# Rotary-key projection moved out of the split-weight product stream into its own column-packed fp32 path beside the first gate

A Trainium2 kernel in Tile, reviewed for correctness before it was run.

## The reference

~~~python
import jax, jax.numpy as jnp
from jax import lax
import numpy as np
D_MODEL = 1024
BATCH = 1
SEQ = 512
DEPTH = 1
DEC_BATCH = 8
DEC_SEQ = 16
PAST_LEN = 512
CHUNK = 64
Q_BLOCK = 128
N_HEADS = D_MODEL // 128
QK_NOPE = 64
QK_ROPE = 32
V_DIM = 64
KV_LORA = D_MODEL // 4
Q_LORA = 3 * KV_LORA
CONV_CH = D_MODEL // 2
CONV_W = 31
D_FF = 4 * D_MODEL
PLE_DIM = 256
ROPE_THETA = 10000.0
RMS_EPS = 1e-6
LN_EPS = 1e-5
SM_SCALE = (QK_NOPE + QK_ROPE) ** -0.5
NEG_INF = -1e30
OFF_KV = Q_LORA
OFF_KR = OFF_KV + KV_LORA
OFF_CONV = OFF_KR + QK_ROPE
OFF_GATE = OFF_CONV + 2 * CONV_CH
IN_W = OFF_GATE + 2 * D_MODEL
kernel_name = 'mla_conformer_parallel_stream_encoder_step'
def rmsnorm(x, g):
    xf = x.astype(jnp.float32)
    y = xf * lax.rsqrt(jnp.mean(xf * xf, axis=-1, keepdims=True) + RMS_EPS)
    return (y * g.astype(jnp.float32)).astype(x.dtype)
def layernorm(x, g, b):
    xf = x.astype(jnp.float32)
    mu = jnp.mean(xf, axis=-1, keepdims=True)
    xc = xf - mu
    y = xc * lax.rsqrt(jnp.mean(xc * xc, axis=-1, keepdims=True) + LN_EPS)
    return (y * g.astype(jnp.float32) + b.astype(jnp.float32)).astype(x.dtype)
def rope(x, pos):
    half = x.shape[-1] // 2
    inv = ROPE_THETA ** (-jnp.arange(half, dtype=jnp.float32) / half)
    ang = pos.astype(jnp.float32)[:, None] * inv[None, :]
    cos = jnp.cos(ang)[:, None, :]
    sin = jnp.sin(ang)[:, None, :]
    x1 = x[..., :half].astype(jnp.float32)
    x2 = x[..., half:].astype(jnp.float32)
    out = jnp.concatenate([x1 * cos - x2 * sin, x2 * cos + x1 * sin], axis=-1)
    return out.astype(x.dtype)
def attend(q_lat, q_rope, lat, kr, q_pos, k_pos):
    s = (jnp.einsum('bqhc,bkc->bhqk', q_lat, lat)
         + jnp.einsum('bqhr,bkr->bhqk', q_rope, kr)).astype(jnp.float32) * SM_SCALE
    mask = (k_pos // CHUNK)[None, :] <= (q_pos // CHUNK)[:, None]
    s = jnp.where(mask, s, NEG_INF)
    p = jax.nn.softmax(s, axis=-1).astype(lat.dtype)
    return jnp.einsum('bhqk,bkc->bqhc', p, lat)
def blocked_attend(q_lat, q_rope, lat, kr, q_pos, k_pos):
    B, T, H, C = q_lat.shape
    if T <= Q_BLOCK or T % Q_BLOCK != 0:
        return attend(q_lat, q_rope, lat, kr, q_pos, k_pos)
    nb = T // Q_BLOCK
    ql = q_lat.reshape(B, nb, Q_BLOCK, H, C).transpose(1, 0, 2, 3, 4)
    qr = q_rope.reshape(B, nb, Q_BLOCK, H, QK_ROPE).transpose(1, 0, 2, 3, 4)
    qp = q_pos.reshape(nb, Q_BLOCK)
    out = lax.map(lambda a: attend(a[0], a[1], lat, kr, a[2], k_pos), (ql, qr, qp))
    return out.transpose(1, 0, 2, 3, 4).reshape(B, T, H, C)
def encoder_layer(x, p_emb, q_pos, cache_lat, cache_kr, cache_cv,
                  norm_mix_g, w_in, q_norm_g, w_uq, kv_norm_g, w_uk, w_uv, w_attn_out,
                  conv_w, conv_b, conv_ln_g, conv_ln_b, w_conv_out, w_out,
                  norm_ffn_g, w_ff_up, w_ff_down, ple_norm_g, w_ple_gate, w_ple_proj):
    B, T, _ = x.shape
    h = rmsnorm(x, norm_mix_g)
    z = h @ w_in
    c_q = z[..., :OFF_KV]
    c_kv = z[..., OFF_KV:OFF_KR]
    k_r = z[..., OFF_KR:OFF_CONV]
    u2 = z[..., OFF_CONV:OFF_GATE]
    g = z[..., OFF_GATE:]
    q = jnp.einsum('bsc,chd->bshd', rmsnorm(c_q, q_norm_g), w_uq)
    q_nope = q[..., :QK_NOPE]
    q_rope = rope(q[..., QK_NOPE:], q_pos)
    q_lat = jnp.einsum('bshd,chd->bshc', q_nope, w_uk)
    latent = rmsnorm(c_kv, kv_norm_g)
    k_rope = rope(k_r[:, :, None, :], q_pos)[:, :, 0, :]
    if cache_lat is None:
        lat_all, kr_all, k_pos = latent, k_rope, q_pos
        u_hist = jnp.zeros((B, CONV_W - 1, CONV_CH), x.dtype)
    else:
        lat_all = jnp.concatenate([cache_lat, latent], axis=1)
        kr_all = jnp.concatenate([cache_kr, k_rope], axis=1)
        k_pos = jnp.arange(cache_lat.shape[1] + T)
        u_hist = cache_cv
    o_lat = blocked_attend(q_lat, q_rope, lat_all, kr_all, q_pos, k_pos)
    o = jnp.einsum('bshc,chd->bshd', o_lat, w_uv).reshape(B, T, N_HEADS * V_DIM)
    attn_branch = o @ w_attn_out
    u = u2[..., :CONV_CH] * jax.nn.sigmoid(u2[..., CONV_CH:])
    u_ext = jnp.concatenate([u_hist, u], axis=1)
    dw = lax.conv_general_dilated(u_ext, conv_w[:, None, :], (1,), 'VALID',
                                  dimension_numbers=('NWC', 'WIO', 'NWC'),
                                  feature_group_count=CONV_CH) + conv_b
    conv_branch = jax.nn.silu(layernorm(dw, conv_ln_g, conv_ln_b)) @ w_conv_out
    gate_a = jax.nn.sigmoid(g[..., :D_MODEL])
    gate_c = jax.nn.sigmoid(g[..., D_MODEL:])
    x = x + (gate_a * attn_branch + gate_c * conv_branch) @ w_out
    x = x + jnp.square(jax.nn.relu(rmsnorm(x, norm_ffn_g) @ w_ff_up)) @ w_ff_down
    x = x + jax.nn.sigmoid(rmsnorm(x, ple_norm_g) @ w_ple_gate) * (p_emb @ w_ple_proj)
    return x, latent, k_rope, u_ext[:, -(CONV_W - 1):]
def setup_inputs(seed: int = 0) -> dict:
    key = jax.random.key(seed)
    ks = jax.random.split(key, 32)
    f32 = jnp.float32
    L = DEPTH
    def nrm(k, shape, scale):
        return jax.random.normal(k, shape, f32) * scale
    def gain(k, n):
        return 1.0 + 0.1 * jax.random.normal(k, (L, n), f32)
    return {
        'x_prompt': nrm(ks[0], (BATCH, SEQ, D_MODEL), 1.0),
        'x_sample': nrm(ks[1], (DEC_BATCH, DEC_SEQ, D_MODEL), 1.0),
        'p_prompt': nrm(ks[2], (L, BATCH, SEQ, PLE_DIM), 1.0),
        'p_sample': nrm(ks[3], (L, DEC_BATCH, DEC_SEQ, PLE_DIM), 1.0),
        'cache_kv_latent': nrm(ks[4], (L, DEC_BATCH, PAST_LEN, KV_LORA), 1.0),
        'cache_k_rope': nrm(ks[5], (L, DEC_BATCH, PAST_LEN, QK_ROPE), 1.0),
        'cache_conv': nrm(ks[6], (L, DEC_BATCH, CONV_W - 1, CONV_CH), 0.5),
        'norm_mix_g': gain(ks[7], D_MODEL),
        'w_in': nrm(ks[8], (L, D_MODEL, IN_W), D_MODEL ** -0.5),
        'q_norm_g': gain(ks[9], Q_LORA),
        'w_uq': nrm(ks[10], (L, Q_LORA, N_HEADS, QK_NOPE + QK_ROPE), Q_LORA ** -0.5),
        'kv_norm_g': gain(ks[11], KV_LORA),
        'w_uk': nrm(ks[12], (L, KV_LORA, N_HEADS, QK_NOPE), KV_LORA ** -0.5),
        'w_uv': nrm(ks[13], (L, KV_LORA, N_HEADS, V_DIM), KV_LORA ** -0.5),
        'w_attn_out': nrm(ks[14], (L, N_HEADS * V_DIM, D_MODEL), (N_HEADS * V_DIM) ** -0.5),
        'conv_w': nrm(ks[15], (L, CONV_W, CONV_CH), CONV_W ** -0.5),
        'conv_b': nrm(ks[16], (L, CONV_CH), 0.01),
        'conv_ln_g': gain(ks[17], CONV_CH),
        'conv_ln_b': nrm(ks[18], (L, CONV_CH), 0.01),
        'w_conv_out': nrm(ks[19], (L, CONV_CH, D_MODEL), CONV_CH ** -0.5),
        'w_out': nrm(ks[20], (L, D_MODEL, D_MODEL), D_MODEL ** -0.5),
        'norm_ffn_g': gain(ks[21], D_MODEL),
        'w_ff_up': nrm(ks[22], (L, D_MODEL, D_FF), D_MODEL ** -0.5),
        'w_ff_down': nrm(ks[23], (L, D_FF, D_MODEL), D_FF ** -0.5),
        'ple_norm_g': gain(ks[24], D_MODEL),
        'w_ple_gate': nrm(ks[25], (L, D_MODEL, D_MODEL), D_MODEL ** -0.5),
        'w_ple_proj': nrm(ks[26], (L, PLE_DIM, D_MODEL), PLE_DIM ** -0.5),
        'final_norm_g': 1.0 + 0.1 * jax.random.normal(ks[27], (D_MODEL,), f32),
    }
def reference(x_prompt, x_sample, p_prompt, p_sample, cache_kv_latent, cache_k_rope, cache_conv,
              norm_mix_g, w_in, q_norm_g, w_uq, kv_norm_g, w_uk, w_uv, w_attn_out,
              conv_w, conv_b, conv_ln_g, conv_ln_b, w_conv_out, w_out,
              norm_ffn_g, w_ff_up, w_ff_down, ple_norm_g, w_ple_gate, w_ple_proj, final_norm_g):
    t_prompt = x_prompt.shape[1]
    t_sample = x_sample.shape[1]
    past = cache_kv_latent.shape[2]
    pos_p = jnp.arange(t_prompt)
    pos_s = past + jnp.arange(t_sample)
    xp, xs = x_prompt, x_sample
    lat_p, kr_p, cv_p, lat_s, kr_s, cv_s = [], [], [], [], [], []
    for i in range(DEPTH):
        lw = (norm_mix_g[i], w_in[i], q_norm_g[i], w_uq[i], kv_norm_g[i], w_uk[i], w_uv[i],
              w_attn_out[i], conv_w[i], conv_b[i], conv_ln_g[i], conv_ln_b[i], w_conv_out[i],
              w_out[i], norm_ffn_g[i], w_ff_up[i], w_ff_down[i], ple_norm_g[i], w_ple_gate[i],
              w_ple_proj[i])
        xp, a, b, c = encoder_layer(xp, p_prompt[i], pos_p, None, None, None, *lw)
        lat_p.append(a)
        kr_p.append(b)
        cv_p.append(c)
        xs, a, b, c = encoder_layer(xs, p_sample[i], pos_s, cache_kv_latent[i], cache_k_rope[i],
                                    cache_conv[i], *lw)
        lat_s.append(a)
        kr_s.append(b)
        cv_s.append(c)
    y_prompt = rmsnorm(xp, final_norm_g)
    y_sample = rmsnorm(xs, final_norm_g)
    return (y_prompt, y_sample, jnp.stack(lat_p), jnp.stack(kr_p), jnp.stack(cv_p),
            jnp.stack(lat_s), jnp.stack(kr_s), jnp.stack(cv_s))
_drawn_inputs = setup_inputs
def setup_inputs(seed=0):
    import zlib
    import numpy as np
    out = dict(_drawn_inputs(seed))
    spreads = {}
    factors = {'cache_k_rope': 2.779,
     'q_norm_g': 8.0,
     'conv_b': 8.0,
     'conv_ln_b': 8.0,
     'ple_norm_g': 4.638}
    for name, (base, spread) in spreads.items():
        noise = np.random.default_rng([zlib.crc32(name.encode()), seed]).standard_normal(out[name].shape)
        drawn = base * np.exp(spread * noise) if base else spread * noise
        out[name] = __import__('jax').numpy.asarray(drawn.astype(out[name].dtype))
    for name, factor in factors.items():
        out[name] = (out[name] * factor).astype(out[name].dtype)
    return out
~~~

## The kernel before

This version passed the check below.

Parts that the change does not touch are left out, as marked.

~~~python
from contextlib import ExitStack
import concourse.bass as bass
import concourse.tile as tile
from concourse import mybir
from concourse.masks import make_identity
from concourse._compat import with_exitstack
F32 = mybir.dt.float32
F32R = mybir.dt.float32r
AF = mybir.ActivationFunctionType
ALU = mybir.AluOpType
AX = mybir.AxisListType
P = 128
D = 1024
NP_ = 512
NB = 8
NQ = 16
NS = NB * NQ
T = NP_ + NS
HT = T // 2
NT = T // P
H = 8
DN = 64
DR = 32
HALF = DR // 2
C = 256
QL = 768
CC = 512
W = 31
HIST = W - 1
FF = 4096
PLE = 256
EPS = 1e-6
LN_EPS = 1e-5
SM_SCALE = 96 ** -0.5
NEG = -1e30
NT_RING = 9
SPLIT = 5
SO_LAG = 2.0
QR_TAPS = (4, 1)
GLU_TAPS = (0, 0, 3, 5, 5, 4)
CQ_TAPS, QN_TAPS, GATE_TAPS = (0, 0, 3, 4, 4, 4), (0, 1, 2, 4), 5
POOL_SLABS = [f"w_gate_{i}" for i in range(8)] + ["w_q_4", "w_q_5"]
FFN_SLOPE, FFN_WAIT = 0.01, 0.2
POOL_LOW = (0, 1, 2, 3)
POOL_ROWS = 0
LOCK = 0.7
SA_TAPS = 0
EXP_AT, QB = 2, "s"
KV_TAPS, KR_TAPS = 4, 2
CSQ = "DVE2"
PSCALE = "DVE2"
NORM = ("DVE2", "DVE2", "ACT")
XSUM = bass.MemoryType.PSUM
VLOW = "POOL"
COMB = "DVE2"
MERGE = "DVE2"
SQ = ("M", "M", "M", "A")
SQ2, START, SQ3 = "POOL", "POOL", "POOL"
UP_S = ("POOL", "POOL", "POOL", "DVE2")
DN_S = ("POOL", "POOL", "POOL", "POOL")
DN_T = ("POOL", "DVE2", "POOL", "POOL")
UP_PS = (1, 0)
DN_PS = (1, 1, 1, 1)
VB = 3
UP_LOW = ()
LOW_T = ("B22",)
FAST = (0, 1, 2, 3, 4, 5, 6)
W_GROUP, K_UNIT, WAIT, SLOPE = 11.5, 9.0, 0.25, 0.003
VALUES_COST = 0.8
G_MIX, G_Q, G_KV, G_FFN, G_PLE, G_FIN = 0, 8, 14, 16, 24, 32
LN_G, LN_B, CB, NCOLS = 40, 44, 48, 52
class Slots:
    def __init__(self, pool, prefix, n, cols):
        self.pool, self.prefix, self.cols = pool, prefix, cols
        self.free_ = [f"{prefix}{i}" for i in range(n)]
        self.tag = {}
    def get(self, shape, name, dt=F32):
        tag = self.free_.pop(0)
        t = self.pool.tile(shape, dt, tag=tag, name=name)
        self.tag[id(t)] = (tag, t)
        return t
    def free(self, *ts):
        for t in ts:
            self.free_.append(self.tag.pop(id(t))[0])
class Plan:
    def __init__(self, slope, wait):
        self.slope, self.wait = slope, wait
        self.ops, self.port, self.pools, self.held = [], [], {}, {}
    def op(self, eng, cost, fn, deps, key, get="", put=""):
        if eng == "DVE2":
            eng, port = "DVE", True
        else:
            port = eng == "POOL"
        self.port.append(port and LOCK > 0)
        self.ops.append((eng, cost, fn, [d if isinstance(d, tuple) else (d, self.wait) for d in deps], key, get, put))
        return len(self.ops) - 1
    def new(self, kind, pool, shape, name):
        tag = self.pools[kind].pop(0)
        t = pool.tile(shape, F32, tag=tag, name=name)
# ... lines 100 to 105 left out
    def run(self):
        ops = self.ops
        free, begin, end = {}, {}, {}
        room = {k: [0.0] * len(v) for k, v in self.pools.items()}
        users = [[] for _ in ops]
# ... lines 111 to 115 left out
        while able:
            best = None
            for i, t in able.items():
                eng, _, _, _, key, get, _ = ops[i]
                t = max(t, free.get(eng, 0.0), free.get("port", 0.0) if self.port[i] else 0.0)
                for k in get:
                    n = get.count(k)
# ... lines 123 to 131 left out
            begin[i], end[i] = t, t + cost
            free[eng] = t + cost
            if self.port[i]:
                free["port"] = t + LOCK * cost
            for k in put:
                room[k].append(t + cost)
# ... lines 138 to 144 left out
def encoder_step_kernel(ctx: ExitStack, tc: tile.TileContext, a: dict, o: dict):
    nc = tc.nc
    cpool = ctx.enter_context(tc.tile_pool(name="cpool", bufs=1))
    qpool = ctx.enter_context(tc.tile_pool(name="qpool", bufs=1))
    wraw = ctx.enter_context(tc.tile_pool(name="wraw", bufs=3))
    wspl = ctx.enter_context(tc.tile_pool(name="wspl", bufs=3))
    tpool = ctx.enter_context(tc.tile_pool(name="tpool", bufs=NT_RING))
    spool = ctx.enter_context(tc.tile_pool(name="spool", bufs=10))
    psum = {}
    def psum_phase(kind):
        if psum:
            psum["ctx"].close()
        psum["ctx"] = ExitStack()
        psum["pool"] = psum["ctx"].enter_context(
            tc.tile_pool(
                name=f"ps_{kind}", bufs={"wide": 4, "conv": 3}.get(kind, 1), space=bass.MemoryType.PSUM, reuse_waits="tile"
            )
        )
    psum_phase("wide")
    ctx.callback(lambda: psum["ctx"].close())
    Q = Slots(qpool, "q", 14, 2560)
    R = Slots(cpool, "r", 2, 640)
    def tmp(shape, name, dt=F32):
        return tpool.tile(shape, dt, tag="t", name=name)
    def mm_ps(name):
        return psum["pool"].tile([P, 2, 512], F32, tag="mm", name=name)
    def halves(ps, m=P):
        return ps[:m, :, :HT]
    def v2(ap):
        return ap.rearrange("p (s n) -> p s n", s=2)
    vec = cpool.tile([P, NCOLS], F32, name="vec")
    nc.scalar.dma_start(vec, a["vec"])
    ident = cpool.tile([P, P], F32, name="ident")
    make_identity(nc, ident)
    ones = cpool.tile([P, P], F32, name="ones")
    nc.gpsimd.memset(ones, 1.0)
    cols_ = cpool.tile([P, 16], F32, name="cols")
    pw = cols_[:, :4]
    nc.gpsimd.memset(pw[:, 0:1], -0.5)
    nc.gpsimd.memset(pw[:, 1:2], -1.0)
    def col(base, i):
        return vec[:, base + i : base + i + 1]
    jobs = []
    def slabs(name, n, cols):
        for i in range(n):
            jobs.append((a[name][i], cols, f"{name}_{i}"))
    slabs("w_glu", 8, 1024)
    slabs("w_kv", 2, 1024)
    slabs("w_kr", 1, 512)
    slabs("w_cq", 6, 1024)
    slabs("w_q", 6, 768)
    slabs("w_gate", 16, 1024)
    slabs("w_conv_out", 4, 1024)
    slabs("w_ukv", 2, 1024)
    jobs += [(a["w_ukT"][i], 1024, f"w_ukT_{i}") for i in range(2)]
    for b in range(NB):
        jobs += [(a[f"cache_{n}"][b], 1024, f"cache_{n}_{b}") for n in "TV"]
    slabs("w_attn_out", 4, 1024)
    slabs("w_out", 8, 1024)
    def up_jobs(n):
        return [(a["w_up"][2 * n + i], 1024, f"up_{2 * n + i}") for i in range(2)] if n < 16 else []
    jobs += up_jobs(0) + up_jobs(1)
    for c in range(8):
        jobs += up_jobs(2 * c + 2) + up_jobs(2 * c + 3)
        jobs += [(a["w_down"][4 * c + j], 1024, f"down_{c}_{j}") for j in range(4)]
    jobs.append((a["w_pp"][0], 1024, "pp_0"))
    for m in range(8):
        if m == SPLIT - 1:
            jobs.append((a["w_pp"][1], 1024, "pp_1"))
        jobs.append((a["w_pg"][m], 1024, f"pg_{m}"))
    ready = []
    pos = [0]
    raws = []
    def fetch():
        if pos[0] < len(jobs):
            src, cols, nm = jobs[pos[0]]
            pos[0] += 1
            raw = wraw.tile([P, 1024], F32, tag="raw", name=f"raw_{nm}")
            nc.sync.dma_start(raw[: src.shape[0], :cols], src)
            raws.append((raw, cols, nm))
    def prep():
        if not raws:
            fetch()
        if not raws:
            return
        raw, cols, nm = raws.pop(0)
        if nm.startswith("w_ukT"):
            ready.append((raw, None))
            fetch()
            return
        hi = wspl.tile([P, 1056], F32R, tag="hi", name=f"hi_{nm}")
        lo = wspl.tile([P, 1056], F32R, tag="lo", name=f"lo_{nm}")
        if nm.startswith("cache_T"):
            hv, lv = (t.rearrange("p (c n) -> p c n", c=2)[:, :, :512] for t in (hi, lo))
            rv = raw.rearrange("p (c n) -> p c n", c=2)
        else:
            hv, lv, rv = hi[:, :cols], lo[:, :cols], raw[:, :cols]
        nc.scalar.activation(hv, rv, AF.Identity)
        def low(eng=nc.gpsimd if nm in POOL_SLABS else nc.vector):
# ... lines 244 to 249 left out
    def flush():
        while lows:
            lows.pop(0)[1]()
    def slab(ahead=3):
        while len(ready) < ahead and (raws or pos[0] < len(jobs)):
            prep()
# ... lines 256 to 259 left out
    ctx.enter_context(tc.manual_schedule())
    queues = {"after": [], "start": []}
    def run_due(which):
        q = queues[which]
# ... lines 264 to 267 left out
        for _, fn in due:
            fn()
    def after(n, fn):
        queues["after"].append([n, fn])
    def start(n, fn):
        queues["start"].append([n, fn])
    def mms(ps, ws, xs, m=P, first=True, last=True):
        n = len(ws)
        for k, ((wh, wl), (xh, xl)) in enumerate(zip(ws, xs)):
# ... lines 277 to 280 left out
            ):
                for s in range(2):
                    nc.tensor.matmul(ps[:m, s, :HT], w_, x_[:, s * HT : (s + 1) * HT], start=st_, stop=sp)
    def product(name, ws, xs, m=P, ntaps=0):
        run_due("start")
        taps(ntaps)
        flush()
        ps = mm_ps(name)
        mms(ps, ws, xs, m)
        run_due("after")
        return ps
    def blocks(sl, idx, m=P):
        hi, lo = sl
        return [(hi[:, i * m : (i + 1) * m], lo[:, i * m : (i + 1) * m]) for i in idx]
# ... lines 295 to 320 left out
    def colsum(src, name):
        ps = mm_ps(name)
        for s in range(2):
            nc.tensor.matmul(ps[:, s, :HT], ones, src[:, s * HT : (s + 1) * HT], start=True, stop=True)
        return ps
    def tok_sum(src, name):
        ps = mm_ps(name)[:, 0, :NT]
        for t in range(NT):
            nc.tensor.matmul(ps[:, t : t + 1], src[:, t * P : (t + 1) * P], ones[:, 0:1], start=True, stop=True)
        return ps
    def small(name):
        return spool.tile([P, NT], F32, tag="st", name=name)
    def rstd(ssum, width, eps, name, which=0, out=None):
        ps = tok_sum(ssum, f"ps_{name}")
        r = small(name) if out is None else out
        nc.vector.tensor_scalar(out=r, in0=ps, scalar1=1.0 / width, scalar2=eps, op0=ALU.mult, op1=ALU.add)
        nc.gpsimd.tensor_tensor(out=r, in0=r, in1=pw[:, which : which + 1].to_broadcast([P, NT]), op=ALU.pow)
        return r
    def diag(r, name):
        dg = tmp([P, T], f"dg_{name}")
        nc.vector.tensor_tensor(
            out=dg.rearrange("p (t n) -> p t n", t=NT),
            in0=ident[:, None, :].to_broadcast([P, NT, P]),
            in1=r[:, :, None].to_broadcast([P, NT, P]),
            op=ALU.mult,
        )
        return dg
    def row(out, dg, name):
        ps = colsum(dg, f"psb_{name}")
        nc.scalar.activation(v2(out), halves(ps), AF.Copy)
    def sqsum(acc, src, first, name):
        if first:
            nc.scalar.activation(acc, src, AF.Square)
        else:
            sq = tmp([P, T], name)
            nc.scalar.activation(sq, src, AF.Square)
            nc.gpsimd.tensor_tensor(out=acc, in0=acc, in1=sq, op=ALU.add)
    def sqsum_ps(acc, ps, first, name):
        if first:
            nc.scalar.activation(v2(acc), halves(ps), AF.Square)
        else:
            sq = tmp([P, T], name)
            nc.scalar.activation(v2(sq), halves(ps), AF.Square)
            nc.gpsimd.tensor_tensor(out=acc, in0=acc, in1=sq, op=ALU.add)
    def big(name):
        t = [[Q.get([P, 4, T], f"{name}{p}{i}", F32R) for i in range(2)] for p in "hl"]
        return t, [(t[0][k // 4][:, k % 4, :], t[1][k // 4][:, k % 4, :]) for k in range(8)]
    def drop(t):
        for p in t:
            Q.free(*p)
    keep = Q.get([P, 2560], "keep")
    cos = keep[:, : 2 * T].rearrange("p (i n) -> p i n", i=2)
    latn = keep[:, 1280:1536]
    latS = keep[:, 1536:1792].rearrange("p (c n) -> p c n", c=2)
    KR = keep[:96, 1792:2432]
    cw = keep[:, 2432 : 2432 + 4 * W]
    uP = Q.get([P, 4, HIST + NP_], "uP")
    uS = Q.get([P, 4, NB, HIST + NQ], "uS")
# ... lines 379 to 381 left out
    def conv_ops():
        for ct in range(1, 4):
            ps = psum["pool"].tile([P, 2, 512], F32, tag="cv", name=f"cv{ct}", bufs=1)
# ... lines 385 to 403 left out
    def conv_ops0():
        for j in range(W):
            wj = cw[:, j : j + 1]
            t = acc[:, 0, :] if j == 0 else tmp([P, T], f"tap{j}")
            bias = col(CB, 0) if j == 0 else 0.0
            nc.scalar.activation(t[:, :NP_], uP[:, 0, j : j + NP_], AF.Identity, bias=bias, scale=wj)
# ... lines 410 to 425 left out
    nc.scalar.activation(pw[:, 2:3], pw[:, 0:1], AF.Sigmoid)
    hT_t, hT = big("hT")
    r1 = R.get([P, T], "r1")
    r1c, r1sq = cols_[:, 4 : 4 + NT], cols_[:, 10 : 10 + NT]
    ssum_x = tmp([P, T], "ssum_x")
    def glu_out(ct, psa, psb):
        ga = tmp([P, T], f"ga{ct}")
        nc.vector.tensor_tensor(out=v2(ga), in0=halves(psa), in1=v2(r1), op=ALU.mult)
        gb = tmp([P, T], f"gb{ct}")
        nc.vector.tensor_tensor(out=v2(gb), in0=halves(psb), in1=v2(r1), op=ALU.mult)
        nc.scalar.activation(gb, gb, AF.Sigmoid)
        nc.gpsimd.tensor_tensor(out=uP[:, ct, HIST:], in0=ga[:, :NP_], in1=gb[:, :NP_], op=ALU.mult)
# ... lines 438 to 444 left out
    for i in range(2):
        t = [wraw.tile([P, 1024], F32, tag="raw", name=f"raw_first{i}")]
        t += [wspl.tile([P, 1056], F32R, tag=g, name=f"{g}_first{i}") for g in ("hi", "lo")]
        first.append((*t, jobs[i][0]))
    pos[0] = 2
    cuts = {0: (0, 128), 1: (128, 512), 3: (512, 1024)}
    xt = [tmp([P, T], f"xt{k}") for k in range(4)]
    def first_loads(k):
        if k > 3:
            xt.append(tmp([P, T], f"xt{k}"))
        nc.sync.dma_start(xt[k], a["xT"][k * P : (k + 1) * P, :])
        for raw, _, _, src in first if k in cuts else ():
            c0, c1 = cuts[k]
            nc.sync.dma_start(raw[:, c0:c1], src[:, c0:c1])
    for k in range(4):
        first_loads(k)
    psa, psb = mm_ps("glu_a0"), mm_ps("glu_b0")
    for _ in range(8):
        nc.tensor.matmul(psa[:, 0, :P], ones, ones, start=True, stop=True)
    wts = [blocks(f[1:3], range(8)) for f in first]
    for k in range(8):
        nc.scalar.activation(hT[k][0], xt[k], AF.Identity, scale=col(G_MIX, k))
        if k in cuts:
            c0, c1 = cuts[k]
            for raw, hi, _, _ in first:
                nc.scalar.activation(hi[:, c0:c1], raw[:, c0:c1], AF.Identity)
        nc.vector.scalar_tensor_tensor(
            out=hT[k][1], in0=xt[k], scalar=col(G_MIX, k), in1=hT[k][0].bitcast(F32), op0=ALU.mult, op1=ALU.subtract
        )
        if k in cuts:
            for raw, hi, lo, _ in first:
                nc.vector.tensor_tensor(
                    out=lo[:, c0:c1], in0=raw[:, c0:c1], in1=hi[:, c0:c1].bitcast(F32), op=ALU.subtract
                )
        if XSUM == "POOL":
            if k % 2 == 0:
                sqsum(ssum_x, xt[k], k == 0, f"sqx{k}")
            else:
                sq = tmp([P, T], f"sqx{k}")
                nc.vector.tensor_tensor(out=sq, in0=xt[k], in1=xt[k], op=ALU.mult)
                nc.gpsimd.tensor_tensor(out=ssum_x, in0=ssum_x, in1=sq, op=ALU.add)
        elif k == 0:
            sum_ps = mm_ps("sum_x")
            nc.scalar.activation(halves(sum_ps), v2(xt[k]), AF.Square)
        else:
            sq = tmp([P, T], f"sqx{k}")
            nc.scalar.activation(sq, xt[k], AF.Square)
            nc.vector.tensor_tensor(
                out=v2(ssum_x) if k == 7 else halves(sum_ps), in0=halves(sum_ps), in1=v2(sq), op=ALU.add
            )
        for ps, w_ in zip((psa, psb), wts):
            mms(ps, w_[k : k + 1], hT[k : k + 1], first=k == 0, last=k == 7)
        if k + 4 < 8:
            first_loads(k + 4)
        if k in (3, 5):
            fetch()
    nc.gpsimd.memset(uP[:, :, 0:HIST], 0.0)
    psa1 = mm_ps("glu_a1")
    wa = blocks(slab(), range(8))
    flush()
    nc.sync.dma_start(uS, a["conv_hist"])
    nc.sync.dma_start(cw, a["conv_w"])
    mms(psa1, wa[:4], hT[:4], last=False)
    rstd(ssum_x, D, EPS, "r1", out=r1c)
    dg = diag(r1c, "r1")
    mms(psa1, wa[4:7], hT[4:7], first=False, last=False)
    row(r1, dg, "r1")
    mms(psa1, wa[7:], hT[7:], first=False)
    nc.vector.tensor_tensor(out=r1sq, in0=r1c, in1=r1c, op=ALU.mult)
    glu_out(0, psa, psb)
    for ct in range(1, 4):
        if ct > 1:
            if ct == 2:
                psum_phase("conv")
            psa1 = product(f"glu_a{ct}", blocks(slab(), range(8)), hT, ntaps=GLU_TAPS[2 * ct - 2])
        psb1 = product(f"glu_b{ct}", blocks(slab(), range(8)), hT, ntaps=GLU_TAPS[2 * ct - 1])
        glu_out(ct, psa1, psb1)
    start(2, lambda: nc.sync.dma_start(o["conv_p"], uP[:, :, NP_:]))
    start(2, lambda: nc.sync.dma_start(o["conv_s"], uS[:, :, :, NQ:]))
    kv = Q.get([P, 4, T], "kv")
    nc.sync.dma_start(cos, a["rope"])
    latHL = Q.get([P, 2, 2, NP_], "latHL", F32R)
    ssum_kv = tmp([P, T], "ssum_kv")
    for m in range(2):
        ps = product(f"kv{m}", blocks(slab(), range(8)), hT, ntaps=KV_TAPS)
        nc.scalar.activation(v2(kv[:, m, :]), halves(ps), AF.Copy)
        sqsum(ssum_kv, kv[:, m, :], m == 0, f"sqkv{m}")
    def joint_rstd(ssum, width, name, scale, rc, rsq):
        ps = tok_sum(ssum, f"ps_{name}")
        r = small(name)
        nc.vector.scalar_tensor_tensor(out=r, in0=ps, scalar=1.0 / width, in1=rsq, op0=ALU.mult, op1=ALU.mult)
        nc.vector.tensor_scalar(out=r, in0=r, scalar1=EPS, scalar2=None, op0=ALU.add)
        nc.gpsimd.tensor_tensor(out=r, in0=r, in1=pw[:, 0:1].to_broadcast([P, NT]), op=ALU.pow)
        nc.vector.scalar_tensor_tensor(out=r, in0=r, scalar=scale, in1=rc, op0=ALU.mult, op1=ALU.mult)
        return r
    def chain(out, ssum, width, name, scale, then):
        def a1():
            r = joint_rstd(ssum, width, name, scale, r1c, r1sq)
            start(1, lambda: a2(r))
        def a2(r):
            dg = diag(r, name)
            after(1, lambda: a3(dg))
        def a3(dg):
            row(out(), dg, name)
            then()
        after(1, a1)
    rkv = []
    def rkv_row():
        rkv.append(tmp([P, T], "rkv"))
        return rkv[0]
    def kv_norm():
        def lat_out():
            for m in range(2):
                nc.vector.scalar_tensor_tensor(
                    out=kv[:, 2 + m, :], in0=kv[:, m, :], scalar=col(G_KV, m), in1=rkv[0], op0=ALU.mult, op1=ALU.mult
                )
            split(latHL[:, 0], latHL[:, 1], kv[:, 2:4, :NP_])
            nc.gpsimd.tensor_copy(latS, kv[:, 2:4, NP_:])
            after(1, lat_new)
        start(1, lat_out)
    def lat_new():
        ps = mm_ps("latnew")[:, 0, :]
        for m in range(2):
            nc.tensor.transpose(ps[:, m * P : (m + 1) * P], kv[:, 2 + m, NP_:], ident)
            nc.sync.dma_start(o["lat"][m * P : (m + 1) * P, :], kv[:, 2 + m, :])
        nc.scalar.activation(latn, ps[:, :C], AF.Copy)
        Q.free(kv)
    chain(rkv_row, ssum_kv, C, "rkv", 1.0, kv_norm)
    snk = keep[:DR, 1792:2432]
    nc.sync.dma_start(snk, a["rope_k"])
    ps = product("kr", blocks(slab(), range(8), 64), hT, 64, ntaps=KR_TAPS)
    kra = tmp([P, T], "kra")
    krb = tmp([P, T], "krb")
    nc.vector.tensor_tensor(out=v2(kra[:DR]), in0=ps[:DR, :, :HT], in1=v2(r1[:DR]), op=ALU.mult)
    nc.vector.tensor_tensor(out=v2(krb[:DR]), in0=ps[DR : 2 * DR, :, :HT], in1=v2(r1[DR : 2 * DR]), op=ALU.mult)
    nc.gpsimd.tensor_tensor(out=kra[:DR], in0=kra[:DR], in1=cos[:DR, 0, :], op=ALU.mult)
    nc.vector.tensor_tensor(out=krb[:DR], in0=krb[:DR], in1=snk, op=ALU.mult)
    def kr_sum():
        nc.vector.tensor_tensor(out=kra[:DR], in0=kra[:DR], in1=krb[:DR], op=ALU.add)
        start(1, kr_out)
    def kr_out():
        nc.sync.dma_start(o["kr"], kra[:DR])
        nc.sync.dma_start(KR[64:96, :], kra[:DR])
    start(1, kr_sum)
    def rope_pair(xa, xb, n, name, out):
        cs, sn = cos[:n, 0, :], cos[:n, 1, :]
        o1 = tmp([P, T], f"o1_{name}")
        o2 = tmp([P, T], f"o2_{name}")
        nc.gpsimd.tensor_tensor(out=o1[:n], in0=xa, in1=cs, op=ALU.mult)
        nc.gpsimd.tensor_tensor(out=o2[:n], in0=xb, in1=cs, op=ALU.mult)
        t1 = tmp([P, T], f"t1_{name}")
        t2 = tmp([P, T], f"t2_{name}")
        nc.vector.tensor_tensor(out=t1[:n], in0=xb, in1=sn, op=ALU.mult)
        nc.vector.tensor_tensor(out=t2[:n], in0=xa, in1=sn, op=ALU.mult)
        def fin():
            nc.vector.tensor_tensor(out=o1[:n], in0=o1[:n], in1=t1[:n], op=ALU.subtract)
            nc.vector.tensor_tensor(out=o2[:n], in0=o2[:n], in1=t2[:n], op=ALU.add)
            start(1, lambda: out(o1, o2))
        start(1, fin)
    cqA = [Q.get([P, 4, T], f"cq{i}", F32R) for i in range(3)]
    cq = [(cqA[0][:, k, :], cqA[1][:, k, :]) for k in range(4)] + [
        (cqA[2][:, k, :], cqA[2][:, 2 + k, :]) for k in range(2)
    ]
    cbc = R.get([P, T], "cbc")
    ssum_cq = tmp([P, T], "ssum_cq")
    for m in range(6):
        ps = product(f"cq{m}", blocks(slab(), range(8)), hT, ntaps=CQ_TAPS[m])
        split(v2(cq[m][0]), v2(cq[m][1]), halves(ps), col(G_Q, m))
        sqsum_ps(ssum_cq, ps, m == 0, f"sqcq{m}")
    chain(lambda: cbc, ssum_cq, QL, "cbc", SM_SCALE, lambda: None)
    qT = [Q.get([96, 4, T], f"qT{i}") for i in range(2)]
    xr = []
    for m in range(2):
        ps = product(f"qr{m}", blocks(slab(), range(6)), cq, ntaps=QR_TAPS[m])
        xr.append(tmp([P, T], f"qr{m}"))
        nc.scalar.activation(v2(xr[m]), halves(ps), AF.Copy)
    def qr_out(o1, o2):
        for i, ot in enumerate((o1, o2)):
            for h in range(H):
                nc.sync.dma_start(
                    qT[h // 4][64 + i * HALF : 64 + (i + 1) * HALF, h % 4, :], ot[h * HALF : (h + 1) * HALF]
                )
    def rope_queries():
        for i in range(2):
            engines[CSQ].tensor_tensor(out=cos[:, i, :], in0=cos[:, i, :], in1=cbc, op=ALU.mult)
        rope_pair(xr[0], xr[1], P, "q", qr_out)
    start(1, rope_queries)
    for m in range(4):
        ps = product(f"qn{m}", blocks(slab(), range(6)), cq, ntaps=QN_TAPS[m])
        for j in range(2):
            h = 2 * m + j
            nc.vector.tensor_tensor(
                out=v2(qT[h // 4][:DN, h % 4, :]),
                in0=ps[j * DN : (j + 1) * DN, :, :HT],
                in1=v2(cbc[j * DN : (j + 1) * DN]),
                op=ALU.mult,
            )
    Q.free(*cqA)
    R.free(cbc)
    def gate(name, ntaps):
        t, ap = [], []
        for m in range(8):
            ps = product(f"{name}{m}", blocks(slab(), range(8)), hT, ntaps=ntaps if name == "sc" or m == 0 else 0)
            if m % 4 == 0:
                t.append(Q.get([P, 4, T], f"{name}{m // 4}"))
            ap.append(t[-1][:, m % 4, :])
            g_ = tmp([P, T], f"{name}r{m}")
            nc.vector.tensor_tensor(out=v2(g_), in0=halves(ps), in1=v2(r1), op=ALU.mult)
            nc.scalar.activation(ap[m], g_, AF.Sigmoid)
        return t, ap
    sc_t, sc = gate("sc", GATE_TAPS)
    def conv_end():
        taps(4 * W)
        Q.free(uP, uS)
        start(1, ln_sum)
    swT = []
    def ln_sum():
        s1, s2 = tmp([P, T], "lnsum"), tmp([P, T], "lnsum2")
        nc.gpsimd.tensor_tensor(out=s1, in0=acc[:, 0, :], in1=acc[:, 1, :], op=ALU.add)
        nc.vector.tensor_tensor(out=s2, in0=acc[:, 2, :], in1=acc[:, 3, :], op=ALU.add)
        nc.vector.tensor_tensor(out=s1, in0=s1, in1=s2, op=ALU.add)
        after(1, lambda: ln_mean(s1))
    def ln_mean(s1):
        ps = colsum(s1, "ps_mu")
        mu = tmp([P, T], "mu")
        nc.scalar.activation(v2(mu), halves(ps), AF.Copy, scale=1.0 / CC)
        start(1, lambda: ln_center(mu))
    def ln_center(mu):
        ssum = tmp([P, T], "ssum_ln")
        for ct in range(4):
            nc.vector.tensor_tensor(out=acc[:, ct, :], in0=acc[:, ct, :], in1=mu, op=ALU.subtract)
            sqsum(ssum, acc[:, ct, :], ct == 0, f"sqln{ct}")
        after(2, lambda: ln_stat(ssum))
    def ln_stat(ssum):
        r = rstd(ssum, CC, LN_EPS, "rln")
        start(1, lambda: ln_diag(r))
    def ln_diag(r):
        dg = diag(r, "rln")
        after(1, lambda: ln_row(dg))
    def ln_row(dg):
        rln = tmp([P, T], "rln")
        row(rln, dg, "rln")
        start(1, lambda: ln_norm(rln))
    def ln_norm(rln):
        for ct in range(4):
            nc.vector.tensor_tensor(out=acc[:, ct, :], in0=acc[:, ct, :], in1=rln, op=ALU.mult)
        sg = [tmp([P, T], f"sg{ct}") for ct in range(4)]
        for ct in range(4):
            nc.scalar.activation(sg[ct], acc[:, ct, :], AF.Sigmoid, bias=col(LN_B, ct), scale=col(LN_G, ct))
            nc.gpsimd.tensor_scalar(
                out=acc[:, ct, :],
                in0=acc[:, ct, :],
                scalar1=col(LN_G, ct),
                scalar2=col(LN_B, ct),
                op0=ALU.mult,
                op1=ALU.add,
            )
        start(1, lambda: ln_swish(sg))
    def ln_swish(sg):
        for ct in range(4):
            nc.vector.tensor_tensor(out=sg[ct], in0=sg[ct], in1=acc[:, ct, :], op=ALU.mult)
        Q.free(acc)
        def fin():
            swT.extend(Q.get([P, 4, T], f"sw{i}", F32R) for i in range(2))
# ... lines 709 to 716 left out
    drop(hT_t)
    R.free(r1)
    passes = ((0, 0), (0, 1), (1, 0))
    kTs = [Q.get([P, 2560], f"kT{i}") for i in range(2)]
# ... lines 721 to 728 left out
    def key_load(b):
        for r in range(3):
            nc.sync.dma_start(krs[b % 2][32 * r : 32 * (r + 1), :], a["cache_krT"][b])
    def qrs_split(g):
        src = qT[g][64:96, :, NP_:].rearrange("p h (b q) -> p b h q", b=NB)
# ... lines 734 to 737 left out
    def loads():
        nc.sync.dma_start(wuv, a["w_uv"])
        for g in range(2):
            for i in range(4):
                nc.sync.dma_start(kT[g][64:96, i, :], KR[64:96, :NP_])
        for b in range(2):
            key_load(b)
    after(2, loads)
    after(3, lambda: qrs_split(0))
    after(4, lambda: qrs_split(1))
    sw = [(swT[0][:, k, :], swT[1][:, k, :]) for k in range(4)]
    for j in range(4):
        sl = slab()
        if j == EXP_AT:
            nc.scalar.activation(pw[:, 2:3], pw[:, 0:1], AF.Exp)
        for i in range(2):
            m = 2 * j + i
            ps = product(f"co{m}", blocks(sl, range(4 * i, 4 * i + 4)), sw)
            nc.vector.tensor_tensor(out=v2(sc[m]), in0=halves(ps), in1=v2(sc[m]), op=ALU.mult)
    assert not any(queues.values())
    Q.free(*swT)
    vTs = Q.get([P, 2560], "vT")
    vT = vTs[:, :2048].rearrange("p (t n) -> p t n", t=4)
# ... lines 761 to 767 left out
    NK = 512 + NQ
    HK = NK // 2
# ... lines 770 to 859 left out
    def krn_hi():
        for r in range(3):
            nc.scalar.activation(krn[32 * r : 32 * (r + 1), :], KR[64:96, NP_:], AF.Identity)
    def krn_raw():
        bx["t"] = ring("krn32")
        nc.vector.tensor_copy(bx["t"][32:64, :NS], KR[64:96, NP_:])
    def krn_lo():
        nc.vector.tensor_tensor(
# ... lines 868 to 905 left out
    def group(b):
# ... lines 907 to 924 left out
        def scores():
            kt = [t.rearrange("p (c n) -> p c n", c=2) for t in keys["t"]]
            parts = [(qhl[:, i, ct, :], kt[j][:, ct, :]) for ct in range(2) for i, j in passes]
            parts.append((qrs[:, b].rearrange("p h q -> p (h q)"), ks))
            s["ps"] = bank("s", f"ss{b}", 2)
            for i, ps in enumerate(s["ps"]):
                for n_, (w_, x_) in enumerate(parts):
                    nc.tensor.matmul(
                        ps[:, :HK],
                        w_,
                        x_[:, i * HK : (i + 1) * HK],
                        start=n_ == 0,
                        stop=n_ == len(parts) - 1,
                    )
        def maxima():
# ... lines 940 to 944 left out
        def exps():
            s["p"] = ring(f"p{b}")
            for i, ps in enumerate(s["ps"]):
                row_exp(s["p"][:, i * HK : (i + 1) * HK], ps[:, :HK], s["nm"][:, 0:1], s["rs"][:, i : i + 1])
        def turn():
            for k in range(4):
                nc.tensor.transpose(s["ps"][0][:, k * P : (k + 1) * P], s["p"][:, k * P : (k + 1) * P], ident)
            nc.tensor.transpose(s["ps"][1][:NQ, :P], s["p"][:, 512:NK], ident)
            plan.give(s["p"])
        def p_hi():
# ... lines 955 to 966 left out
        def new_load():
            nc.sync.dma_start(ln, latn2[b * NQ : (b + 1) * NQ, :])
        def values():
            s["x"] = bank("x", f"sx{b}")
# ... lines 971 to 987 left out
        def back():
            for ct in range(2):
                nc.tensor.transpose(
                    s["x"][:, C + ct * P : C + (ct + 1) * P], orow[:, ct * P : (ct + 1) * P], ident
                )
        def out():
# ... lines 994 to 1020 left out
        S = op("PE", 1.6, scores, kd + [klo, kh, kn_, qh, qlo], key, get="ss")
# ... lines 1022 to 1024 left out
        ex = op("ACT", 0.92, exps, [mx], key, get="t")
        tr = op("PE", 0.54, turn, [ex], key, put="t")
        ph = op("ACT", 0.48, p_hi, [tr], key, get="tt")
        pn = op("DVE", 0.47, p_new, [tr, (ph, -0.48)], key)
# ... lines 1029 to 1038 left out
    def unit(u, h, ts):
# ... lines 1040 to 1082 left out
        for k in range(max(ts) + 1):
            for t in ts:
                if t >= k:
                    col0.setdefault(k, n)
                    order.append((n, cols[t] + k * P))
                    n += P
        def turn():
            for d0, s0 in order:
                nc.tensor.transpose(s["ps"][:, d0 : d0 + P], s["p"][:, s0 : s0 + P], ident)
            plan.give(s["p"])
        def copy():
            s["pT"] = ring(f"pTp{h}_{ts[0]}")
            nc.scalar.activation(s["pT"][:, :n], s["ps"][:, :n], AF.Copy)
            plan.give(s["ps"])
        cst = {(3,): (0.87, 0.7, 0.66, 0.55, 0.44, 0.48), (0, 1): (0.65, 0.9, 0.8, 0.65, 0.33, 0.37)}.get(
            ts, (0.65, 0.6, 0.56, 0.45, 0.33, 0.37)
        )
        S = op("PE", cst[0], scores, kv_done[h // 2], key, get="p")
# ... lines 1101 to 1103 left out
        nm = op(who, {"POOL": 0.2 + 0.98 * off / 512, "ACT": cst[2]}.get(who, cst[3] - 0.1), norm, [nm], key)
        tr = op("PE", cst[4], turn, [nm], key, put="t")
        cp = op("ACT", cst[5], copy, [tr], key, get="t", put="p")
        return cp, s, col0
    def pair_values(u, h, ts, cps):
# ... lines 1109 to 1112 left out
        def values():
            if first:
                pair["o"] = bank("o", f"o{h // 2}")
            for k in range(max(ts) + 1):
                q0 = max(0, k - ts[0]) * P
                for i, (_, s, col0) in enumerate(cps):
                    r0 = i * 64
                    nc.tensor.matmul(
# ... lines 1121 to 1124 left out
                        stop=k == max(ts),
                        skip_group_check=True,
                    )
            plan.give(*[s["pT"] for _, s, _ in cps])
# ... lines 1129 to 1246 left out
    loads = []
    def load(nm, key):
        bx = {}
        i = len(loads)
# ... lines 1251 to 1265 left out
    def pair(name):
        plan.pools["w"].pop()
        ts = [wspl.tile([P, 1056], F32R, tag=g, name=f"{g}_{name}") for g in ("hi", "lo")]
# ... lines 1269 to 1494 left out
    def up(n, key):
# ... lines 1496 to 1536 left out
        UL = ["POOL" if i in UP_LOW else "DVE2" for i in range(4)]
# ... lines 1538 to 1629 left out
        X = opnd
# ... lines 1631 to 1649 left out
    UNITS = ("B11", "T1", "T2", "B22", "T3", "B21", "T4")
# ... lines 1651 to 1709 left out
    def down(c, key, opnds):
        slots, unit, fd = opnds
        W = 256
        for j in range(4):
# ... lines 1714 to 1738 left out
            def lo(tile, dst, src, give=(), eng=nc.vector, bx=bx):
# ... lines 1740 to 1743 left out
                return go
            def raw(c0, c1, r_=r_):
                return lambda: r_["t"][:, c0:c1]
            def S(c0, c1, bx=bx):
# ... lines 1748 to 1761 left out
            B = slice(0, 3 * W)
            h3_ = take(0.74, hi("B", B, raw(W, 4 * W), True), [p3], kw + 3)
            LOW_ = ("POOL", 1.85, nc.gpsimd) if j in POOL_LOW else ("DVE2", 0.87, nc.vector)
# ... lines 1765 to 1930 left out
    T_UP, T_DN = 11.4, 22.8
# ... lines 1932 to 2014 left out
    def gate_row(m, key):
# ... lines 2016 to 2037 left out
        def times_pv():
            nc.vector.tensor_tensor(out=bx["g"], in0=bx["g"], in1=pv[m], op=ALU.mult)
            plan.give(pv[m])
        def total():
            nc.vector.tensor_tensor(out=x2[m], in0=x2[m], in1=bx["g"], op=ALU.add)
        def square():
# ... lines 2044 to 2072 left out
    def tail(q):
# ... lines 2074 to 2133 left out
        def sig(m):
            g_ = gt[m][:, c]
            nc.scalar.activation(g_, g_, AF.Sigmoid)
        def total(m):
            g_ = gt[m][:, c]
            nc.vector.tensor_tensor(out=g_, in0=g_, in1=pv[m][:, c], op=ALU.mult)
# ... lines 2140 to 2198 left out
_OUTS = {
# ... lines 2200 to 2205 left out
def _layout(i):
# ... lines 2207 to 2268 left out
    pos = np.concatenate([np.arange(NP_), np.tile(512 + np.arange(NQ), NB)]).astype(np.float32)
    inv = np.float32(10000.0) ** (-np.arange(HALF, dtype=np.float32) / np.float32(HALF))
    ang = (pos[None, :] * inv[:, None]).astype(np.float32)
    a["rope"] = np.stack([np.tile(np.cos(ang), (H, 1)), np.tile(np.sin(ang), (H, 1))], 1).astype(np.float32)
    a["rope_k"] = np.concatenate([-np.sin(ang), np.sin(ang)], 0).astype(np.float32)
    return a
def kernel(**inputs):
# ... lines 2276 to 2282 left out
    for name, v in _layout(inputs).items():
        v = _np.ascontiguousarray(v)
        arrays[f"in_{name}_dram"] = v
        a[name] = nc.dram_tensor(
            f"in_{name}_dram", v.shape, _mybir.dt.from_np(v.dtype), kind="ExternalInput"
        ).ap()
    for name, shape in _OUTS.items():
        o[name] = nc.dram_tensor(f"out_{name}_dram", shape, F32, kind="ExternalOutput").ap()
# ... lines 2291 to 2309 left out
~~~

## The change

The rotary key has only 32 output columns, so a full three-pass product wastes most of the PE array on it. The change drops `w_kr` from the weight stream, folds the mix-norm gain into the raw weight, reloads `xT` in two halves, and runs four 32-column fp32 matmuls side by side in the four PSUM quadrants. A 0/1 `fold` matrix then sums the four quarters and also produces the half-swapped copy that the rotation needs. The steps are spread over the first gate products through the `start` and `after` queues.

~~~diff
--- before.py
+++ after.py
@@ -45,9 +45,9 @@
 POOL_ROWS = 0
 LOCK = 0.7
 SA_TAPS = 0
 EXP_AT, QB = 2, "s"
-KV_TAPS, KR_TAPS = 4, 2
+KV_TAPS = 4
 CSQ = "DVE2"
 PSCALE = "DVE2"
 NORM = ("DVE2", "DVE2", "ACT")
 XSUM = bass.MemoryType.PSUM
@@ -189,9 +189,8 @@
         for i in range(n):
             jobs.append((a[name][i], cols, f"{name}_{i}"))
     slabs("w_glu", 8, 1024)
     slabs("w_kv", 2, 1024)
-    slabs("w_kr", 1, 512)
     slabs("w_cq", 6, 1024)
     slabs("w_q", 6, 768)
     slabs("w_gate", 16, 1024)
     slabs("w_conv_out", 4, 1024)
@@ -569,24 +568,8 @@
             nc.sync.dma_start(o["lat"][m * P : (m + 1) * P, :], kv[:, 2 + m, :])
         nc.scalar.activation(latn, ps[:, :C], AF.Copy)
         Q.free(kv)
     chain(rkv_row, ssum_kv, C, "rkv", 1.0, kv_norm)
-    snk = keep[:DR, 1792:2432]
-    nc.sync.dma_start(snk, a["rope_k"])
-    ps = product("kr", blocks(slab(), range(8), 64), hT, 64, ntaps=KR_TAPS)
-    kra = tmp([P, T], "kra")
-    krb = tmp([P, T], "krb")
-    nc.vector.tensor_tensor(out=v2(kra[:DR]), in0=ps[:DR, :, :HT], in1=v2(r1[:DR]), op=ALU.mult)
-    nc.vector.tensor_tensor(out=v2(krb[:DR]), in0=ps[DR : 2 * DR, :, :HT], in1=v2(r1[DR : 2 * DR]), op=ALU.mult)
-    nc.gpsimd.tensor_tensor(out=kra[:DR], in0=kra[:DR], in1=cos[:DR, 0, :], op=ALU.mult)
-    nc.vector.tensor_tensor(out=krb[:DR], in0=krb[:DR], in1=snk, op=ALU.mult)
-    def kr_sum():
-        nc.vector.tensor_tensor(out=kra[:DR], in0=kra[:DR], in1=krb[:DR], op=ALU.add)
-        start(1, kr_out)
-    def kr_out():
-        nc.sync.dma_start(o["kr"], kra[:DR])
-        nc.sync.dma_start(KR[64:96, :], kra[:DR])
-    start(1, kr_sum)
     def rope_pair(xa, xb, n, name, out):
         cs, sn = cos[:n, 0, :], cos[:n, 1, :]
         o1 = tmp([P, T], f"o1_{name}")
         o2 = tmp([P, T], f"o2_{name}")
@@ -651,8 +634,88 @@
             g_ = tmp([P, T], f"{name}r{m}")
             nc.vector.tensor_tensor(out=v2(g_), in0=halves(ps), in1=v2(r1), op=ALU.mult)
             nc.scalar.activation(ap[m], g_, AF.Sigmoid)
         return t, ap
+    def rotary_key():
+        snk = keep[:DR, 1792:2432]
+        nc.sync.dma_start(snk, a["rope_k"])
+        small_ = R.get([P, T], "krw")
+        raw, fold = small_[:, :512].rearrange("p (k n) -> p k n", k=8), small_[:, 512:576]
+        wk = raw[:, :, DR:]
+        nc.sync.dma_start(raw, a["w_kr"][0].rearrange("p (k n) -> p k n", k=8))
+        xk = Q.get([P, 4, T], "xk")
+        bx = {}
+        def load(r):
+            nc.sync.dma_start(xk, a["xT"][r * 512 : (r + 1) * 512, :].rearrange("(i p) t -> p i t", p=P))
+        def gain():
+            nc.gpsimd.tensor_tensor(
+                out=wk,
+                in0=raw[:, :, :DR],
+                in1=vec[:, G_MIX : G_MIX + 8, None].to_broadcast([P, 8, DR]),
+                op=ALU.mult,
+            )
+            nc.gpsimd.tensor_tensor(out=fold[:, :DR], in0=ident[:, 0:32], in1=ident[:, 32:64], op=ALU.add)
+            for i in (2, 3):
+                nc.gpsimd.tensor_tensor(
+                    out=fold[:, :DR], in0=fold[:, :DR], in1=ident[:, 32 * i : 32 * i + 32], op=ALU.add
+                )
+            nc.gpsimd.tensor_copy(fold[:, 32:48], fold[:, 16:32])
+            nc.gpsimd.tensor_copy(fold[:, 48:64], fold[:, 0:16])
+        def quarters(r):
+            if r == 0:
+                bx["ps"] = mm_ps("krp")
+            for s in range(2):
+                for i in range(4):
+                    k = 4 * r + i
+                    nc.tensor.matmul(
+                        bx["ps"][32 * i : 32 * i + 32, s, :HT],
+                        wk[:, k],
+                        xk[:, i, s * HT : (s + 1) * HT],
+                        start=r == 0,
+                        stop=r == 1,
+                        skip_group_check=True,
+                    )
+            if r == 0:
+                load(1)
+                after(1, lambda: quarters(1))
+            else:
+                start(1, parts)
+        def parts():
+            bx["p"] = tmp([P, T], "krp")
+            nc.scalar.activation(v2(bx["p"]), halves(bx["ps"]), AF.Copy)
+            Q.free(xk)
+            bx["c"] = tmp([P, T], "krc")
+            nc.sync.dma_start(bx["c"][:DR], a["rope"][:DR, 0, :])
+            after(1, total)
+        def total():
+            ps = bx["ps"] = mm_ps("kr")
+            for s in range(2):
+                nc.tensor.matmul(
+                    ps[: 2 * DR, s, :HT], fold, bx["p"][:, s * HT : (s + 1) * HT], start=True, stop=True
+                )
+            R.free(small_)
+            start(1, turn)
+        def turn():
+            ps = bx["ps"]
+            kra = bx["a"] = tmp([P, T], "kra")
+            krb = bx["b"] = tmp([P, T], "krb")
+            nc.vector.tensor_tensor(out=v2(kra[:DR]), in0=ps[:DR, :, :HT], in1=v2(r1[:DR]), op=ALU.mult)
+            nc.vector.tensor_tensor(
+                out=v2(krb[:DR]), in0=ps[DR : 2 * DR, :, :HT], in1=v2(r1[DR : 2 * DR]), op=ALU.mult
+            )
+            nc.gpsimd.tensor_tensor(out=kra[:DR], in0=kra[:DR], in1=bx["c"][:DR], op=ALU.mult)
+            nc.vector.tensor_tensor(out=krb[:DR], in0=krb[:DR], in1=snk, op=ALU.mult)
+            start(1, kr_sum)
+        def kr_sum():
+            nc.vector.tensor_tensor(out=bx["a"][:DR], in0=bx["a"][:DR], in1=bx["b"][:DR], op=ALU.add)
+            start(1, kr_out)
+        def kr_out():
+            nc.sync.dma_start(o["kr"], bx["a"][:DR])
+            nc.sync.dma_start(KR[64:96, :], bx["a"][:DR])
+        load(0)
+        start(1, gain)
+        after(1, lambda: quarters(0))
+    rotary_key()
     sc_t, sc = gate("sc", GATE_TAPS)
     def conv_end():
         taps(4 * W)
         Q.free(uP, uS)
~~~

## The check

The check is the build for the chip, then a run in the instruction-level simulator with its race detector on. The run must end, and the outputs must be finite and agree with the reference within bounds. The ways it can end:

A. it passes
B. a data race: two accesses to the same memory (SBUF, PSUM or DRAM) that nothing orders, a PSUM bank conflict among them
C. a semaphore race: a wait that different increments can meet, or an increment or clear that is not ordered with a wait and can change what the wait sees
D. deadlock or hang: instructions wait on each other for ever, whether the build finds the cycle, the simulator stops, or the run times out
E. NaN or inf turns up in an output or on the way
F. wrong values: finite, but they differ from the reference by more than the check allows
G. a read of memory that was never written or still holds another tile's data, or an access out of bounds
H. the build refuses the kernel: no space, an operand or instruction that the hardware rules do not allow, or a check of the builder such as low-precision accumulation
I. the chip stops the program with an error

## The review, before the run

**Step order.** `rotary_key()` queues `start(1, gain)` and `after(1, quarters(0))`. By product this gives:
- sc0: `gain`, then `quarters(0)`
- sc1: `quarters(1)`
- sc2: `parts`, then `total`
- sc3: `turn`
- sc4: `kr_sum`
- sc5: `kr_out`

`r1` is last read at sc3, before `R.free(r1)`. `KR` is written at sc5, before `loads` and the `krn_*` functions read it. The closing `assert not any(queues.values())` is not endangered.

**PSUM slots.** The "conv" phase has three two-bank `mm` slots plus one two-bank `cv` slot, eight banks in all. `krp` stays live from sc0 to the start of sc2. The worst moment holds sc0 or sc2, `krp` and sc1, which is three. `kr` is first written after `parts` has copied `krp` out and after sc1 has been read, so a slot is free. No wait points forward in program order.

**Accumulation bits.** Each (bank `s`, quadrant `i`) gets one matmul with `start=r == 0` and one with `stop=r == 1`. The Trainium skill's PSUM page says a starting matmul clears only the bank and quadrants that it writes. The four starts in one bank therefore do not erase one another. Nothing else writes these banks between the halves. `pair_values` already uses partition-split groups with `skip_group_check=True`.

**SBUF slots.** The second R slot is free after `R.free(cbc)`, and `krw` needs 576 of its 640 columns. For Q, `keep`, `uP`, `uS`, `acc`, four `hT`, `latHL` and two `qT` make 11. Adding `xk` and the first `sc` tile makes 13 of 14. `xk` is freed at sc2, before the second `sc` tile at sc4.

**Shifted chains.** `kv` is now freed after cq2 instead of cq1, still before `qT` needs the fourteenth slot. The `tmp` ring carries at most `krc`, `kra`, `krb`, one gate temporary and a few taps out of nine.

**Ordering.** The `raw` load waits for the last `cbc` reader, and `load(0)` waits for the qn matmuls that read the old `cqA` slot. All of these come earlier in program order, so the SP queue can stall but not close a cycle. `load(1)` overwrites `xk` after `quarters(0)` is emitted, and Tile tracks that write-after-read. Pool writes `fold` only after its instruction that waits for the `raw` DMA.

**Arithmetic.** `wk` overwrites the swapped half of `raw` with the straight half times gain; source and destination columns are disjoint. `xk[:, i]` of half `r` holds rows of block `4 * r + i`, which matches `wk[:, k]`. `fold[p, j]` is 1 where p mod 32 equals j. Its columns 32:48 copy 16:32 and columns 48:64 copy 0:16, so the output holds the key and then its swapped halves. That is what `snk` (−sin, sin) expects.

`cos` has been scaled by `cbc` by now, and `krc` reloads the unscaled rows. The gain enters once, because `xk` holds raw x. Plain fp32 is no less precise than the split passes.

**Initialisation.** All 128 partitions of `krp` are written (4 × 32) over the 320 columns that `halves` reads. All 64 `fold` columns are written. Only `[:DR]` of `krc`, `kra` and `krb` is used.

**Taps and jobs.** Two fewer taps run early, and `taps(4 * W)` drains whatever is left. The `w_kr` job and its `slab()` call go together, so the weight stream stays aligned.

**Least trusted place.** The output slice `bx["ps"][32 * i : 32 * i + 32, s, :HT]` starts at partition 96 when i = 3, with no explicit tile position. Nothing else visible uses a PE output there; `pair_values` stops at 64. The skill's TensorE page lists 96 as a legal column tile and reports a measured 4×4 packing. The hardware rule is met, but a stricter builder check on the inferred position cannot be excluded.

Chances: A 68, B 3, C 1, D 4, E 2, F 4, G 3, H 14, I 1.

Forecast: A.

## The result

The version passed the check. It also gave the right result on a Trainium2 chip.

## Which parts matter

Each of these was run through the same check:

- the change without its part at lines 49 to 49 (from `KV_TAPS, KR_TAPS = 4, 2`) of the kernel before: passed the check
- the change without its part at lines 655 to 655 (from `sc_t, sc = gate("sc", GATE_TAPS)`) of the kernel before: read memory that it had not written, or went out of bounds ("RuntimeError: Attempt to read data for sbuf tensor keep_90 (id: 10) accessed memory that's uninitialized")

## Why

**What the runs decide.** The full change passed. With the added block removed (the part at line 655), the run stopped on an uninitialised read of "sbuf tensor keep_90". `KR` is a slice of `keep`, and within the printed code only `kr_out` writes its rows 64:96. So the new path does feed later readers. Which reader stopped first is not shown. Restoring `KV_TAPS, KR_TAPS = 4, 2` also passed, as expected, because no code uses `KR_TAPS` after the change.

**Four quarters in one bank.** Each `(s, i)` pair gets one matmul with `start=r == 0` and one with `stop=r == 1`, into `bx["ps"][32 * i : 32 * i + 32, s, :HT]`. A starting matmul clears written-bits only in its own bank and quadrants, so four starts in one bank leave one another alone. The second half then adds to the first. A start on both halves would have kept only half of the contraction and given wrong values (not run).

**Reuse of `xk`.** `quarters(0)` is emitted before `load(1)`, so Tile sees a read followed by a write and makes the DMA wait. The second matmuls follow that DMA in code order. With `load(1)` issued before `quarters(0)`, the first quarters would have multiplied the wrong rows of x (not run).

**Slots.** The "conv" phase has three two-bank `mm` slots and one two-bank `cv` slot, eight banks in all. `krp` lives across sc1, and `parts` copies it out at the start of sc2, before `kr` is taken in `total`. So at most three `mm` tiles are live. In SBUF, `krw` takes the R slot freed by `R.free(cbc)`. `xk` takes a slot freed by `Q.free(*cqA)`; with the first `sc` tile this makes 13 of 14. Calling `rotary_key()` immediately before those two frees would have found no free slot in either list (not run).

**Scaled cosine.** `rope_queries` multiplies `cos` by `cbc` in place during the qn products. The old key path used `cos` before that. The new path runs after it, so `nc.sync.dma_start(bx["c"][:DR], a["rope"][:DR, 0, :])` fetches clean rows. Keeping `cos[:DR, 0, :]` would have given finite wrong keys (not run).

**The fold.** Four identity blocks summed give 1 where p mod 32 equals j. Columns 32:48 copy 16:32, and columns 48:64 copy 0:16. One matmul per token half therefore yields the key sum and its half-swapped copy, which matches `snk` with −sin first and sin second. All 64 columns of `fold` are written before use, and all 128 partitions of `krp` are written over the 320 columns per bank that `halves` reads.

**Weight stream.** `slabs("w_kr", 1, 512)` and the matching `slab()` call are removed together. Removing only one would have shifted every later weight by a slab (not run).

**Not settled.** Part of `run_due` and all of `taps` are left out, so the product-by-product schedule is inferred from how `product` calls them. No run isolates any single step inside `rotary_key`. Nothing shown measures whether the change is faster.

## On a chip

The version also gave the right result on a Trainium2 chip, so for this program that question is answered. In general a simulator pass leaves open whether the silicon clears written-bits by bank and quadrant as the four packed starts need; the Trainium skill's PSUM page reports that behaviour as measured on trn2.

## The review in hindsight

The forecast was right. The deciding step was working out the accumulation state by bank and quadrant: "The four starts in one bank therefore do not erase one another." The counts of three `mm` slots and 13 of 14 Q slots closed the deadlock and space suspicions. Noting that "`krc` reloads the unscaled rows" closed the likeliest wrong-value suspicion.

One statement is inaccurate. "`r1` is last read at sc3" holds only for the rotary path, because `gate` reads `v2(r1)` for every product up to its last. The conclusion stands, since `R.free(r1)` comes after both gates in code order.

The place named as least trusted, an output starting at partition 96, was accepted by the builder, the simulator and the chip. The doubt was reasonable, because no other visible matmul output started there.

## What to carry to other kernels

When small matmuls are packed into one PSUM bank and their accumulation groups are open at the same time, each with its own starting matmul, check that each accumulation group has its own 32-partition quadrant, since a starting matmul clears the written-bits of whole quadrants in that bank. When a computation moves later in a kernel, list every tile it reads and look for in-place updates in between; here the cosine table had been scaled and had to be loaded again. Check also that the moved result is still written before its first reader, because with the new block removed the run stopped on an uninitialised read of the tile holding it.
